# Two-layer token mixer with attention, retention, gated recurrence and routed expert MLPs

A Trainium2 kernel in Tile, and a series of changes to it. Each change is traced through the code, then its result is given.

Each layer mixes tokens, and `mix_out` then projects the result, writes normalised rows to `h2d` and routes every token to two of 32 experts through tables of row indices and gates. `moe` runs the experts one after another: GpSimd gathers rows into four `hga`/`hgb` buffers, TensorE transposes and multiplies them, ScalarE and VectorE apply the gate, and GpSimd scatters weighted rows to `yd`. Expert weights stream in on the SP queue through the ring pools `ra`, `rb` and `rc` and, for `w2`, `s.rings`, paced by `s.marks`, `s.oxr1` and `gathers`. Rows past 64 of an expert run under a flag, and rows past 96 go to a `For_i` loop over up to 16 overflow columns, with `nov` read at run time. The framework derives waits from tile accesses, apart from the edges that `s.pace` adds and `tc.declare_no_dep` removes, and a tile's slot returns once all its accessors have finished.

## The kernel

This version passes the check below. Parts that the changes do not touch are left out, as marked.

~~~python
import math
from contextlib import ExitStack
import numpy as np
import concourse.bass as bass
import concourse.tile as tile
from concourse import mybir
F32 = mybir.dt.float32
F16 = mybir.dt.float16
BF = mybir.dt.bfloat16
I32 = mybir.dt.int32
AF = mybir.ActivationFunctionType
ALU = mybir.AluOpType
AX = mybir.AxisListType
PSUM = bass.MemoryType.PSUM
DRAM = bass.MemoryType.DRAM
D = 1024
NCTX = 256
NX = 512
NT = 768
SCALE = 128 ** -0.5
EPS = 1e-6
NE = 32
CAP = 96
NOV = 16
NCOL = NE + NOV
BIG = 1.0e6
WS = 2.0 ** 10
HS = 2.0 ** 5
YS = (2.0 ** 4, 2.0 ** 2)
UN = 1.0 / (WS * HS)
QS = 2.0 ** 4
PS = 2.0 ** 10
CONST_COLS = {}
def const_arrays():
    out = {}
    def put(group, name, a):
        a = np.asarray(a, np.float32)
        parts = out.setdefault(group, [])
        CONST_COLS[name] = (group, sum(p.shape[1] for p in parts), a.shape[1])
        parts.append(a)
    p = np.arange(128)
    rows = lambda a: np.tile(np.asarray(a)[None, :], (128, 1))
    put("ca", "ident", np.eye(128))
    put("cb", "ones", np.full((128, 128), 1.0 / 128))
    put("cb", "all1", np.ones((128, 32)))
    put("cb", "ltri", p[:, None] <= p[None, :])
    put("cb", "utri", p[:, None] >= p[None, :])
    prev = np.where(p[None, :] >= p[:, None], 0.0, -1e30)
    nxt = np.where(p[None, :] <= p[:, None], 0.0, -1e30)
    put("ce", "amask", np.concatenate([prev, np.zeros((128, 128)), nxt], 1))
    row = np.repeat(np.arange(8, dtype=np.float32), 64)
    col = np.tile(np.arange(64, dtype=np.float32), 8)
    inv = (10000.0 ** (-np.arange(0, 64, 2, dtype=np.float32) / 64)).astype(np.float32)
    ar = (row[:, None] * inv[None, :]).astype(np.float32)
    ac = (col[:, None] * inv[None, :]).astype(np.float32)
    put("ce", "ropec", UN * QS * np.concatenate([np.cos(ar), np.cos(ar), np.cos(ac), np.cos(ac)], 1).T)
    put("ce", "ropes", UN * QS * np.concatenate([-np.sin(ar), np.sin(ar), -np.sin(ac), np.sin(ac)], 1).T)
    put("cr", "p64", rows(p % 64))
    put("cr", "p32", rows(64 + p % 32))
    put("cr", "rank4", rows(4 - np.arange(4)))
    put("cr", "iota48", rows(np.arange(48)))
    put("cr", "capm", rows(CAP * np.arange(1, 9)))
    tok = p[:, None] + 128 * np.arange(6)[None, :]
    put("cr", "tok6", np.stack([tok + 1, tok + 1, tok + 1, tok + 1 + 768], 2).reshape(128, 24))
    put("cr", "tok4", np.stack([tok + 1, tok + 1, tok + 1, tok + 1 + 512], 2).reshape(128, 24))
    put("cr", "half", (p // 64)[:, None] - 2.0)
    put("cr", "quart", (p // 32)[:, None] - 4.0)
    return {k: np.ascontiguousarray(np.concatenate(v, 1)) for k, v in out.items()}
CONSTS = const_arrays()
class Kern:
    def __init__(s, ctx, tc, A):
        s.tc, s.nc, s.A, s.ctx = tc, tc.nc, A, ctx
        s.dbg = {k[4:]: v for k, v in A.items() if k.startswith("dbg_")}
        s.tog = 0
    def dump(s, name, view_out, tile_ap):
        if name in s.dbg:
            s.nc.gpsimd.dma_start(view_out(s.dbg[name]), tile_ap)
    def copy(s, out, in_, scale=None):
        s.tog ^= 1
        if s.tog:
            s.nc.scalar.activation(out, in_, AF.Copy, scale=1.0 if scale is None else scale)
        elif scale is None:
            s.nc.vector.tensor_copy(out, in_)
        else:
            s.nc.vector.tensor_scalar(out, in_, scale, None, op0=ALU.mult)
    def pool(s, name, bufs=1, side=None, psum=False):
        kw = dict(space=PSUM) if psum else {}
        return s.tc.tile_pool(name=name, bufs=bufs, side=side, reuse_waits="tile", **kw)
    def wtile(s, name):
        s.wn += 1
        r = s.rings[s.wn % len(s.rings)]
        return r.tile([128, 2048], F32, tag="w", name=name)
# ... lines 93 to 105 left out
    def wsplit(s, views, shape, pool, name="ws", raw=None, v=None, late=False):
# ... lines 107 to 109 left out
        hi = pool.tile([128, 2048], F16, tag=name + "h", name=name + "h").rearrange("p (a b) -> p a b", a=a)
        lo = pool.tile([128, 2048], F16, tag=name + "l", name=name + "l").rearrange("p (a b) -> p a b", a=a)
# ... lines 112 to 117 left out
        return hi, lo
    def mm(s, ps, lhsT, rhs, first, last):
        return s.nc.tensor.matmul(ps, lhsT, rhs, start=first, stop=last)
    def pace(s, ins, after, wait=True):
        cl = mybir.DependencyClass.Sync if wait else mybir.DependencyClass.NoSync
        s.tc.add_manual_dep(ins.ins, after.ins.name, mybir.DependencyInfo(cl, mybir.DependencyReason.DATA), reason="pace")
    def mm3(s, ps, L, R, f, first, last):
        fl, fr = f
        s.mm(ps, fl(L[0]), fr(R[0]), first, False)
        s.mm(ps, fl(L[0]), fr(R[1]), False, False)
        return s.mm(ps, fl(L[1]), fr(R[0]), False, last)
    def build(s):
# ... lines 130 to 133 left out
        s.dram = ctx.enter_context(tc.tile_pool(name="dram", bufs=1, space=DRAM))
        s.small = ctx.enter_context(s.pool("small", bufs=3))
        s.xres = s.dram.tile([NT, D], F32, name="xres")
        s.xmid = [s.dram.tile([NT, D], F32, name=f"xmid{i}") for i in range(2)]
        s.h2d = [s.dram.tile([NT, D], F32, name=f"h2d{i}") for i in range(2)]
        s.yd = [s.dram.tile([2 * NT, D], F32, name=f"yd{i}") for i in range(2)]
        s.modd = [[s.dram.tile([8, 512], F32, name=f"modd{l}_{g}") for g in range(3)] for l in range(2)]
# ... lines 141 to 147 left out
    def cload(s, group, pool, q):
        n = CONSTS[group].shape[1]
        t = pool.tile([128, n], F32, name="c" + group)
# ... lines 151 to 154 left out
    def consts(s, ps):
# ... lines 156 to 158 left out
        s.mhalf = s.const.tile([128, 8], F32, name="mhalf")
        nc.gpsimd.memset(s.mhalf, -0.5)
        rows = s.adap.tile([128, 128], F32, name="vrows")
# ... lines 162 to 170 left out
        s.vfm = s.const.tile([128, 128], F32, name="vfm")
        t = ps.tile([128, 512], F32, tag="g", name="vps")
        nc.tensor.transpose(t[:, :128], rows, s.ident)
        nc.vector.tensor_copy(s.vfm, t[:, :128])
        s.cT = s.adap.tile([128, 8, 2, 16], F32, name="cT")
        sc = s.adap.tile([128, 16], F32, name="silc")
# ... lines 177 to 180 left out
    def ada(s, l, g, ps):
        nc, A = s.nc, s.A
        def rows(dst, src, n):
            for j in range(n):
                nc.gpsimd.dma_start(dst[32 * j:32 * j + 32], src[:, j * 512:(j + 1) * 512].to_broadcast([32, 512]))
        ab = s.adap.tile([128, 512], F32, name="adab")
        rows(ab, A["ada_b"][l:l + 1, 2048 * g:2048 * g + 2048], 4)
        if g == 2:
            nb = s.adap.tile([128, 512], F32, name="adan")
            rows(nb, A["norm_w"][l, 1:2], 2)
        pt = ps.tile([128, 512], F32, tag="a", name="adaps")
# ... lines 192 to 197 left out
        m = s.adap.tile([128, 512], F32, name="modr")
        nc.vector.tensor_tensor(m, pt, ab, op=ALU.add)
        if g == 0:
            t = ps.tile([128, 512], F32, tag="a", name="modt")
            for cb in range(4):
                nc.tensor.transpose(t[:, cb * 128:(cb + 1) * 128], m[:, cb * 128:(cb + 1) * 128], s.ident)
            fm = s.const.tile([128, 2, 2, 8], F32, name=f"modfm{l}")
            tv = t.rearrange("p (cb part j r) -> p part j cb r", cb=4, part=2, j=2)
            nw = s.small.tile([128, 8], F32, name="nwh", bufs=1)
# ... lines 207 to 214 left out
        else:
# ... lines 216 to 218 left out
            t = ps.tile([128, 512], F32, tag="a", name="modt")
# ... lines 220 to 222 left out
            s.modr[l][g] = s.const.tile([128, 2 - l, 8], F32, name=f"modr{l}{g}")
# ... lines 224 to 226 left out
    def ada_half(s, hf, ps):
        nc, A = s.nc, s.A
        ab = s.adap.tile([128, 512], F32, tag=("adab", "adan")[hf], name="adah")
# ... lines 230 to 233 left out
        pt = ps.tile([128, 512], F32, tag="a", name="adaps")
# ... lines 235 to 244 left out
        m = s.adap.tile([128, 512], F32, tag="modr", name="modh")
        nc.vector.tensor_tensor(m, pt, ab, op=ALU.add)
        t = ps.tile([128, 512], F32, tag="a", name="modt")
        for cb in range(4):
            s.ada_end = nc.tensor.transpose(t[:, cb * 128:(cb + 1) * 128], m[:, cb * 128:(cb + 1) * 128], s.ident)
        if hf == 0:
            s.modfm[0] = s.const.tile([128, 2, 2, 8], F32, name="modfm0")
            s.nwh = s.small.tile([128, 8], F32, name="nwh", bufs=1)
# ... lines 253 to 255 left out
        u = s.small.tile([128, 2, 4, 2], F32, name="adau", bufs=2)
# ... lines 257 to 263 left out
    def ada_steps(s, ps, groups):
        for l, g in groups:
            yield from s.ada(l, g, ps)
    def mod_bc(s, l, part, st, pool, tag, q=None):
        t = pool.tile([128, D], F32, tag=tag, name=tag, bufs=1)
# ... lines 269 to 272 left out
    def rstd(s, xt, junk, eng=None):
        nc = s.nc
        ss = s.small.tile([128, 1], F32, name="ss", bufs=4)
        nc.scalar.activation(junk, xt, AF.Square, accum_out=ss)
        v = s.small.tile([128, 1], F32, name="vv", bufs=4)
        (eng or nc.vector).tensor_scalar(v, ss, 1.0 / D, EPS, op0=ALU.mult, op1=ALU.add)
        r = s.small.tile([128, 1], F32, name="rr", bufs=4)
        nc.gpsimd.tensor_tensor(r, v, s.mhalf[:, 0:1], op=ALU.pow)
        return r
    def transpose8(s, dst, src, ps, tag):
        for hf in range(2):
            t = ps.tile([128, 512], F32, tag=tag, name="tp")
# ... lines 285 to 297 left out
    def halves(s, pool, shape, name, bufs=1):
        return [pool.tile(shape, F16, tag=name + x, name=name + x, bufs=bufs) for x in "hl"]
    def split_to(s, dst, src, scale):
        s.nc.scalar.activation(dst[0], src, AF.Copy, scale=scale)
        s.nc.vector.scalar_tensor_tensor(dst[1], src, scale, dst[0], op0=ALU.mult, op1=ALU.subtract)
    def proj_fm(s, ps, w, c0, hT, t0, t1):
        p = ps.tile([128, 512], F32, tag="g", name="px")[:, :t1 - t0]
        for k in range(8):
            s.mm3(p, w, hT, (lambda a: a[:, k, c0:c0 + 128], lambda a: a[:, k, t0:t1]), k == 0, k == 7)
        return p
    def proj_tm(s, ps, hT, t, ws, n):
        p = ps.tile([128, 512], F32, tag="g", name="pv")[:, :n]
# ... lines 310 to 313 left out
    def even(s):
        nc, tc, A = s.nc, s.tc, s.A
        with ExitStack() as es:
# ... lines 317 to 319 left out
            class PS:
                def tile(_, shape, dt, tag, name):
                    return psp.tile(shape, dt, tag=tag, name=name, bufs={"g": 2, "s": 3, "t": 1, "o": 1, "a": 1}[tag])
# ... lines 323 to 332 left out
            xnT = st_.tile([128, 8, NT], F32, name="xnT", bufs=1)
# ... lines 334 to 338 left out
            def x_tile(i, t):
                xt = st_.tile([128, D], F32, name="xt", bufs=5)
# ... lines 341 to 360 left out
            sink = s.const.tile([128, 2, 4], F32, name="sink")
            nc.sync.dma_start(sink[:, 0], A["att_sink"].to_broadcast([128, 4]))
            lg = s.const.tile([128, 8], F32, name="lg")
# ... lines 364 to 367 left out
            def rope(dst, px):
                rot = wk.tile([128, 512], F32, name="rot")
# ... lines 370 to 373 left out
                t1 = wk.tile([128, 512], F32, name="t1")
# ... lines 375 to 377 left out
            def roped(w, c0, dst):
                rope([x[:, NCTX:] for x in dst], s.proj_fm(ps, w, c0, hT, NCTX, NT))
                s.split_to([x[:, :NCTX] for x in dst], s.proj_fm(ps, w, c0, hT, 0, NCTX), UN * QS)
# ... lines 381 to 398 left out
            lgx = s.const.tile([128, 3, 4], F32, name="lgx")
# ... lines 400 to 402 left out
            dl = ph.tile([128, 896], F32, name="dl")
# ... lines 404 to 410 left out
            for h in range(4):
# ... lines 412 to 422 left out
                gt = wk.tile([128, 1280], F32, tag="gt", name="gt")
# ... lines 424 to 433 left out
                    def last():
                        wo[1] = [s.wsplit(None, [4, 512], pool, f"wo{a}1", v=raws[a], late=True) for a in range(2)]
# ... lines 436 to 440 left out
    def attend(s, g, b, aq, ak, av, y, sink, wk, ps):
# ... lines 442 to 444 left out
        mx = s.small.tile([128, 2, 2], F32, name="amx")
        sb = wk.tile([128, 2, 640], F32, tag="A", name="asb")
        pc = ps.tile([128, 512], F32, tag="s", name="spc")
        for hh in range(2):
            qb = lambda a: a[:, hh, b * 128:(b + 1) * 128]
            s.mm3(pc[:, hh * 256:hh * 256 + 256], aq, ak, (qb, lambda a: a[:, g, :NCTX]), True, True)
            if nl:
                sp = ps.tile([128, 512], F32, tag="s", name="sp")
# ... lines 453 to 460 left out
        ng = s.small.tile([128, 2], F32, name="ang")
        sc = SCALE / QS ** 2
        nc.vector.scalar_tensor_tensor(ng, mx[:, :, 1], -sc, sink[:, 1, 2 * g:2 * g + 2], op0=ALU.mult, op1=ALU.min)
        es = s.small.tile([128, 2], F32, name="aes")
        nc.vector.tensor_tensor(es, ng, sink[:, 0, 2 * g:2 * g + 2], op=ALU.add)
        nc.scalar.activation(es, es, AF.Exp)
        sm = s.small.tile([128, 2, 2], F32, name="asm")
# ... lines 468 to 474 left out
        den = s.small.tile([128, 2], F32, name="aden")
# ... lines 476 to 482 left out
        pt = wk.tile([128, 2, 5, 256], F16, tag="gt", name="apt")
        pt = [pt[:, 0], pt[:, 1]]
        for i0 in range(0, len(kbs), 2):
            m_ = min(2, len(kbs) - i0)
            tp = ps.tile([128, 512], F32, tag="t", name="atp")
# ... lines 488 to 492 left out
        o = ps.tile([128, 512], F32, tag="o", name="ao")
# ... lines 494 to 497 left out
    def retain(s, h, qk, v, gt, y, lg, lgx, dl, wk, ps, step, last):
        nc = s.nc
        strips = wk.tile([128, 1536], F32, tag="A", name="strips")
# ... lines 501 to 507 left out
        e1 = wk.tile([128, 2, 128], F32, name="e1", bufs=1)
# ... lines 509 to 516 left out
        for ctx_, q0, n, tiles, tag in ((0, NCTX, NX, (0, 1, 2, 3, 4, 5), "o"), (1, 0, NCTX, (0, 1), "t")):
            o = ps.tile([128, 512], F32, tag=tag, name="ro")[:, :n]
            for i, J in enumerate(tiles):
                sp = ps.tile([128, 512], F32, tag="s", name="rs")[:, :n]
# ... lines 521 to 526 left out
                a = wk.tile([128, 512], F32, name="t1")[:, :n]
# ... lines 528 to 533 left out
            sq = wk.tile([128, 512], F32, name="t1")[:, :n]
            nc.scalar.activation(sq, o, AF.Square, scale=QS ** -2)
            ms = ps.tile([128, 512], F32, tag="s", name="rms")[:, :n]
# ... lines 537 to 543 left out
        for q0, n, o, sq in parts:
            nc.scalar.activation(sq, sq, AF.Exp, scale=-0.5)
            t = wk.tile([128, 512], F32, name="rot")[:, :n]
# ... lines 547 to 549 left out
    def src_rows(s, l, t):
        A = s.A
# ... lines 552 to 554 left out
    def wo_load(s, w_out, a, b):
        wv = w_out.rearrange("(k p) n -> p k n", p=128)
        return s.wload(wv[:, a * 4:a * 4 + 4, b * 512:(b + 1) * 512], [4, 512])
    def route_prep(s, l, streams, ps, tag):
# ... lines 559 to 565 left out
        for st in streams:
            V.tensor_tensor(q, wge, s.modr[l][1][:, st][:, :, None].to_broadcast([128, 8, 36]), op=ALU.mult)
            V.tensor_reduce(red, q.rearrange("p k n -> p n k"), axis=AX.X, op=ALU.add)
            lb = ps.tile([128, 512], F32, tag=tag, name="lb")[:, :36]
            s.mm(lb, s.C["ones"], red, True, True)
            s.bgm[st] = s.const.tile([128, 36], F32, tag="bgm", name="bgm", bufs=2)
            V.scalar_tensor_tensor(s.bgm[st], lb, 128.0, bge, op0=ALU.mult, op1=ALU.add)
    def mix_out(s, l, y, yc0, wo, tiles, ks, ps, tags):
        nc, tc, A = s.nc, s.tc, s.A
        T = len(tiles)
        un = 1.0 / (WS * YS[l])
        with ExitStack() as es:
            R = s.route_state(l, T)
            with ExitStack() as es2:
                bp = es2.enter_context(s.pool(f"mob{l}"))
                wk = es2.enter_context(s.pool(f"mow{l}", bufs=2))
                R["tags"] = tags
                wge = bp.tile([128, 8, 36], F32, name="wge")
                nc.gpsimd.dma_start(wge, A["wge"][l])
                s.marks, xrs = [], {}
                order = [(0, 0), (1, 0), (0, 1), (1, 1)] + [(n, b) for n in range(2, T) for b in range(2)]
                for j, (n, b) in enumerate(order):
                    t = tiles[n]
                    i, c0, st = t - (6 - T), t * 128 - yc0, int(t < 2)
                    if b == 0:
                        if n == 0 or st != int(tiles[n - 1] < 2):
                            m2, m4, m3 = [s.mod_bc(l, part, st, bp, f"m{part}") for part in (2, 4, 3)]
                        xrs[n] = wk.tile([128, D], F32, name="oxr")
                        i_ = nc.sync.dma_start(xrs[n], s.src_rows(l, t))
                        if n == 1:
                            s.oxr1 = i_
                    xr = xrs[n]
                    p = ps.tile([128, 512], F32, tag=tags["po"][j % 3], name="po")
                    for k in ks:
                        mark = s.mm3(p, y, wo[b][k // 4], (lambda a: a[:, k, c0:c0 + 128], lambda a: a[:, k % 4]),
                                     k == ks[0], k == ks[-1])
                    c = slice(b * 512, (b + 1) * 512)
                    nc.vector.scalar_tensor_tensor(p, p, un, m2[:, c], op0=ALU.mult, op1=ALU.mult)
                    nc.vector.tensor_tensor(xr[:, c], xr[:, c], p, op=ALU.add)
                    if b == 0:
                        continue
                    s.marks.append(mark)
                    nc.gpsimd.dma_start(s.xmid[l][t * 128:(t + 1) * 128], xr)
                    xT = wk.tile([128, 8, 128], F32, name="oxT", bufs=1)
                    for hf in range(2):
                        tp = ps.tile([128, 512], F32, tag=tags["tp"], name="tp")
                        for k in range(4 * hf, 4 * hf + 4):
                            nc.tensor.transpose(tp[:, k % 4 * 128:k % 4 * 128 + 128], xr[:, k * 128:(k + 1) * 128], s.ident)
                        f4 = s.modr[l][2][:, st, 4 * hf:4 * hf + 4, None].to_broadcast([128, 4, 128])
                        nc.vector.tensor_tensor(xT[:, 4 * hf:4 * hf + 4], tp.rearrange("p (c n) -> p c n", c=4), f4, op=ALU.mult)
                    lp = ps.tile([128, 512], F32, tag=tags["lp"], name="lp")
                    for k in range(8):
                        s.mm(lp[:, :36], xT[:, k], wge[:, k], k == 0, k == 7)
                    r = s.rstd(xr, wk.tile([128, D], BF, tag="r12", name="ojk", bufs=1))
                    h2 = wk.tile([128, D], F32, name="oh2", bufs=1)
                    nc.vector.scalar_tensor_tensor(h2, xr, r, m4, op0=ALU.mult, op1=ALU.mult)
                    hp = wk.tile([128, D], F32, name="ohp", bufs=1)
                    nc.vector.tensor_tensor(hp.rearrange("q (k p) -> q p k", k=8), h2.rearrange("q (p k) -> q p k", k=8),
                                            m3.rearrange("q (p k) -> q p k", k=8), op=ALU.add)
                    nc.gpsimd.dma_start(s.h2d[l][i * 128:(i + 1) * 128], hp)
                    s.route_tile(R, n, i, lp, r, s.bgm[st], wk, ps)
                s.tables(R, ps, wk)
    def route_state(s, l, T):
        nc = s.nc
        c = lambda shape, nm, dt=F32: s.const.tile(shape, dt, tag=nm, name=f"{nm}{l}")
        R = dict(l=l, T=T, oh=c([128, T, 2, 32], "roh"), pos=c([128, T, 2], "rpos"), gate=c([128, T, 2], "rgate"),
                 cb=c([128, 2 * T + 1, 32], "rcb", BF), tab=[])
        nc.gpsimd.memset(R["cb"][:, T], 0.0)
        if l == 0:
            s.tri = s.const.tile([128, 2, 128], BF, name="tri")
            nc.gpsimd.tensor_tensor(s.tri[:, 0], s.C["ltri"], s.ident, op=ALU.subtract)
            nc.gpsimd.memset(s.tri[:, 1], 1.0)
        s.R = R
        return R
    def route_tile(s, R, m, i, lp, r, bgm, wk, ps):
        nc, V, C = s.nc, s.nc.vector, s.C
        T = R["T"]
        oh, pos, gate, cb = R["oh"][:, i], R["pos"][:, i], R["gate"][:, i], R["cb"]
        n = [0]
        def tl(shape, dt=F32, bufs=2):
            n[0] += 1
            return wk.tile(shape, dt, name=f"r{n[0]}", bufs=bufs)
        L = tl([128, 36])
        V.scalar_tensor_tensor(L, lp[:, :36], r, bgm, op0=ALU.mult, op1=ALU.add)
        G, E = L[:, 0:4], L[:, 4:36]
        gm = tl([128, 4])
        V.tensor_reduce(gm[:, 0:1], G, axis=AX.X, op=ALU.max)
        c = tl([128, 4])
        V.scalar_tensor_tensor(c, G, gm[:, 0:1], C["rank4"], op0=ALU.is_equal, op1=ALU.mult)
        V.tensor_reduce(gm[:, 1:2], c, axis=AX.X, op=ALU.max)
        V.tensor_scalar(c, c, gm[:, 1:2], None, op0=ALU.is_equal)
        V.tensor_scalar(c, c, 1.0, 1e30, op0=ALU.subtract, op1=ALU.mult)
        em = tl([128, 4, 8])
        V.tensor_tensor(em, E.rearrange("p (g e) -> p g e", g=4), c[:, :, None].to_broadcast([128, 4, 8]), op=ALU.add)
        em = em.rearrange("p g e -> p (g e)")
        m8 = tl([128, 8])
        V.max(out=m8, in_=em)
        i8 = tl([128, 8], mybir.dt.uint32)
        V.max_index(out=i8, in_max=m8, in_values=em)
        f2 = tl([128, 2])
        V.tensor_copy(f2, i8[:, 0:2])
        for k in range(2):
            V.tensor_scalar(oh[:, k], C["iota48"][:, 0:32], f2[:, k:k + 1], None, op0=ALU.is_equal)
        V.tensor_tensor(cb[:, m], oh[:, 0], oh[:, 1], op=ALU.add)
        V.tensor_tensor(cb[:, T + 1 + m], cb[:, T + m], cb[:, m], op=ALU.add)
        pp = ps.tile([128, 512], F32, tag=R["tags"]["lp"], name="pp")[:, :32]
        s.mm(pp, s.tri[:, 0], cb[:, m], True, False)
        s.mm(pp, s.tri[:, 1], cb[:, T + m], False, True)
        jk = tl([128, 2, 32])
        for k in range(2):
            V.scalar_tensor_tensor(jk[:, k], pp, 1.0, oh[:, k], op0=ALU.mult, op1=ALU.mult, accum_out=pos[:, k:k + 1])
        tv = C["tok6" if T == 6 else "tok4"][:, 4 * i:4 * i + 4]
        rhs = tl([128, 2, 3, 32], bufs=1)
        for k in range(2):
            for j in range(2):
                V.tensor_scalar(rhs[:, k, j], oh[:, k], tv[:, 2 * k + j:2 * k + j + 1], None, op0=ALU.mult)
        gs = tl([128, 4])
        V.tensor_scalar(gs[:, 0:1], gm[:, 0:1], -1.0, None, op0=ALU.mult)
        eg = tl([128, 4])
        nc.scalar.activation(eg, G, AF.Exp, bias=gs[:, 0:1], accum_out=gs[:, 1:2])
        V.tensor_tensor(gs[:, 2:3], m8[:, 1:2], m8[:, 0:1], op=ALU.subtract)
        nc.scalar.activation(gs[:, 2:3], gs[:, 2:3], AF.Exp)
        V.tensor_scalar(gs[:, 3:4], gs[:, 2:3], 1.0, gs[:, 1:2], op0=ALU.add, op1=ALU.mult)
        V.reciprocal(gate[:, 0:1], gs[:, 3:4])
        V.tensor_tensor(gate[:, 1:2], gs[:, 2:3], gate[:, 0:1], op=ALU.mult)
        for k in range(2):
            V.tensor_scalar(rhs[:, k, 2], oh[:, k], gate[:, k:k + 1], None, op0=ALU.mult)
        if m == 0:
            R["ps"] = [ps.tile([128, 512], F32, tag=t, name="tab" + t)[:, :96] for t in R["tags"]["tab"]]
        sl = tl([128, 2, 2, 128], bufs=1)
        for g, nm in enumerate(("p64", "p32")):
            for k in range(2):
                V.tensor_scalar(sl[:, g, k], C[nm], pos[:, k:k + 1], None, op0=ALU.is_equal)
                s.mm(R["ps"][g], sl[:, g, k], rhs[:, k].rearrange("p a b -> p (a b)"), m == 0 and k == 0, m == T - 1 and k == 1)
    def table(s, R, tp, g, n, wk, name):
        nc, V = s.nc, s.nc.vector
        tv = tp.rearrange("p (a b) -> p a b", a=3)
        mul, half = ((2.0, "half"), (4.0, "quart"))[g]
        z = wk.tile([128, 2, n], F32, tag="r8" if name == "m" else "tz" + name, name="tz" + name, bufs=2 if name == "m" else 1)
        V.tensor_scalar(z, tv[:, 0:2], 0.0, BIG, op0=ALU.is_equal, op1=ALU.mult)
        u = wk.tile([128, 2, n], F32, tag="r8" if name == "m" else "tu" + name, name="tu" + name, bufs=2 if name == "m" else 1)
        V.tensor_scalar(u, tv[:, 0:2], mul, s.C[half], op0=ALU.mult, op1=ALU.add)
        ix = s.const.tile([128, 2, n], I32, name=f"ix{name}{g}{R['l']}")
        V.tensor_tensor(ix, u, z, op=ALU.add)
        gt = s.const.tile([128, n], F32, name=f"gt{name}{g}{R['l']}")
        nc.scalar.activation(gt, tv[:, 2], AF.Copy)
        return ix, gt
    def tables(s, R, ps, wk):
        R["tab"] = [s.table(R, R["ps"][g], g, 32, wk, "m") for g in range(2)]
        T = R["T"]
        pp = ps.tile([128, 512], F32, tag=R["tags"]["lp"], name="cnt")[:, :32]
        s.mm(pp, s.tri[:, 1], R["cb"][:, 2 * T], True, True)
        R["tot"] = s.const.tile([128, 32], F32, tag="tot", name=f"tot{R['l']}")
        s.nc.vector.tensor_copy(R["tot"], pp)
        R["fl"] = s.const.tile([128, 32], I32, tag="fl", name=f"fl{R['l']}")
        s.nc.vector.tensor_scalar(R["fl"], R["tot"], 64.0, None, op0=ALU.is_gt)
    def overflow(s, R, mp, bank):
        nc, V, C = s.nc, s.nc.vector, s.C
        T, l = R["T"], R["l"]
        J = 2 * T
        n = [0]
        def tl(shape, dt=F32):
            n[0] += 1
            return mp.tile(shape, dt, name=f"o{n[0]}")
        def tt(o, a, b, op):
            V.tensor_tensor(o, a, b, op=op)
# ... lines 732 to 734 left out
        ge = tl([128, J, 8])
        tt(ge, pkf[:, :, None].to_broadcast([128, J, 8]), C["capm"][:, None, :].to_broadcast([128, J, 8]), ALU.is_ge)
        jj = tl([128, J])
        V.tensor_reduce(jj, ge, axis=AX.X, op=ALU.add)
        slot = tl([128, J])
        V.scalar_tensor_tensor(slot, jj, -float(CAP), pkf, op0=ALU.mult, op1=ALU.add)
        oe = tl([128, 32, 8])
        tt(oe, tot[:, :, None].to_broadcast([128, 32, 8]), C["capm"][:, None, :].to_broadcast([128, 32, 8]), ALU.is_gt)
        ov = tl([128, 3, 32])
        V.tensor_reduce(ov[:, 0], oe, axis=AX.X, op=ALU.add)
# ... lines 745 to 754 left out
        oi = s.const.tile([128, NOV + 1], I32, name=f"oi{l}")
# ... lines 756 to 765 left out
        o16 = tl([128, J, NOV])
        tt(o16, C["iota48"][:, None, 1:NOV + 1].to_broadcast([128, J, NOV]), oc[:, :, None].to_broadcast([128, J, NOV]),
           ALU.is_equal)
        rhs = tl([128, J, 3, NOV])
        tv = C["tok6" if T == 6 else "tok4"][:, :4 * T].rearrange("p (j a) -> p j a", a=2)
        for i in range(2):
            tt(rhs[:, :, i], o16, tv[:, :, i:i + 1].to_broadcast([128, J, NOV]), ALU.mult)
        gf = R["gate"].rearrange("p t k -> p (t k)")
        tt(rhs[:, :, 2], o16, gf[:, :, None].to_broadcast([128, J, NOV]), ALU.mult)
        R["otab"] = []
        for g, nm in enumerate(("p64", "p32")):
            sl = mp.tile([128, J, 128], F32, name="osl")
            tt(sl, C[nm][:, None, :].to_broadcast([128, J, 128]), slot[:, :, None].to_broadcast([128, J, 128]), ALU.is_equal)
            tp = bank[:, 128 + 128 * g:128 + 128 * g + 3 * NOV]
            for j in range(J):
                s.mm(tp, sl[:, j], rhs[:, j].rearrange("p a b -> p (a b)"), j == 0, j == J - 1)
            R["otab"].append(s.table(R, tp, g, NOV, mp, f"o{g}"))
        R["oi"] = oi
    def moe(s, l):
# ... lines 785 to 788 left out
        w2 = A["moe_w2"][l].rearrange("e (k p) n -> e p k n", p=128)
        hv = [s.h2d[l][:ntok].rearrange("t (h n) -> (t h) n", h=m) for m in (2, 4)]
        yv = [s.yd[l][:2 * ntok].rearrange("t (h n) -> (t h) n", h=m) for m in (2, 4)]
        with ExitStack() as es:
            rb = es.enter_context(s.pool(f"ringb{l}", bufs=(2, 3)[l], side="right"))
            ra = es.enter_context(s.pool(f"ringa{l}", bufs=4, side="right"))
            rc = es.enter_context(s.pool(f"ringc{l}", side="right")) if l == 0 else rb
            mp = es.enter_context(s.pool(f"moe{l}"))
            wk = es.enter_context(s.pool(f"moew{l}", bufs=2))
            pst = es.enter_context(s.pool(f"moet{l}", bufs=2, psum=True))
            psa = es.enter_context(s.pool(f"moea{l}", bufs=3, psum=True))
            pso = es.enter_context(s.pool(f"moeo{l}", psum=True))
            psy = es.enter_context(s.pool(f"moey{l}", bufs=2, psum=True))
            NG = 4
            hg = []
            for i in range(NG):
                a = mp.tile([128, 512], F32, name=f"hga{i}")
                b = mp.tile([128, 256], F32, name=f"hgb{i}")
                nc.gpsimd.memset(a, 0.0)
                nc.gpsimd.memset(b, 0.0)
                hg.append((a, b))
            scat, turn, chain, gathers = [], [0], [], []
            ahead = [-1, -1, -2, -2] + [[0, 0, 1, 1, 2, 2, 3, 3, 5, 5], [0, 0, 0, 1, 1, 1, 2, 2, 3, 3]][l]
            def columns(e):
                return [(ix[:, 0, e:e + 1], ix[:, 1, e:e + 1], gt[:, e:e + 1]) for ix, gt in s.R["tab"]]
            def gather(e, cols):
                for g, m in ((0, 2), (1, 4)):
                    i = nc.gpsimd.indirect_dma_start(
                        out=hg[e % NG][g], out_offset=None, in_=hv[g],
                        in_offset=bass.IndirectOffsetOnAxis(ap=cols[g][0], axis=0),
                        bounds_check=ntok * m - 1, oob_is_err=False)
                    if e in (0, 1):
                        tc.keep_in_program_order(i)
                    gathers.append(i)
            def scatter(yt, cols, g):
                m = (2, 4)[g]
                i = nc.gpsimd.indirect_dma_start(
                    out=yv[g], out_offset=bass.IndirectOffsetOnAxis(ap=cols[g][1], axis=0),
                    in_=yt, in_offset=None, bounds_check=2 * ntok * m - 1, oob_is_err=False)
                for j in (scat if len(scat) < 2 * NE else scat[:2 * NE - 2] + scat[2 * NE:]):
                    tc.declare_no_dep(i.ins, j.ins, reason="other rows")
                scat.append(i)
            def at(wv, e, k0, k1):
                if isinstance(e, int):
                    return wv[e, :, k0:k1]
                return wv[bass.ds(e, 1), :, k0:k1].rearrange("a p k n -> (a p) k n")
            def wdma(e, dst, src):
                x = nc.sync.dma_start(dst, src)
                if isinstance(e, int):
                    if chain:
                        s.pace(x, chain[-1], False)
                    if len(chain) < len(ahead):
                        if ahead[len(chain)] >= 0:
                            s.pace(x, s.marks[ahead[len(chain)]])
                        elif ahead[len(chain)] == -2:
                            s.pace(x, s.oxr1, True)
                    elif len(chain) < len(ahead) + 2:
                        s.pace(x, gathers[3])
                    chain.append(x)
            def load13(e):
                r = []
                for a in range(2):
                    t = (ra, ra, ra, ra, rb, rb, rc)[turn[0] % 7].tile([128, 2, 4, 512], F32, name="mw")
                    turn[0] += 1
                    for i, wv in enumerate((w1, w3)):
                        wdma(e, t[:, i], at(wv, e, 4 * a, 4 * a + 4))
                    r.append(t)
                return r
            def load2(e):
                r = [s.wtile("mw").rearrange("p (a b) -> p a b", a=2) for _ in range(2)]
                for a in range(2):
                    wdma(e, r[a], at(w2, e, 2 * a, 2 * a + 2))
                return r
            def xpose(e, g):
                n = (4, 2)[g]
                x = wk.tile([128, n, 128], F32, name="xa" if g == 0 else "xb")
                t = pst.tile([128, 512], F32, tag="t", name="xt")
                for c in range(n):
                    i = nc.tensor.transpose(t[:, c * 128:(c + 1) * 128], hg[e % NG][g][:, c * 128:(c + 1) * 128], s.ident)
                    if e < 2:
                        tc.keep_in_program_order(i)
                v = t[:, :n * 128].rearrange("p (c n) -> p c n", c=n)
                if g == 0:
                    nc.scalar.activation(x, v, AF.Copy)
                else:
                    nc.vector.tensor_copy(x, v)
                return x
            zero = mp.tile([128, 256], BF, name="zero")
            nc.gpsimd.memset(zero, 0.0)
            def when(e, work, out):
                if e not in flag:
                    flag[e] = nc.values_load(s.R["fl"][0:1, e:e + 1], engines=[mybir.EngineType.PE], min_val=0, max_val=1)
                with tc.If(flag[e] > 0) as c:
                    work()
                with c.Else():
                    s.mm(out[:, :256], zero[:, :128], zero, True, True)
            def up_a(w, x):
                pa = psa.tile([128, 512], F32, tag="a", name="pa")
                for k in range(8):
                    wt = w[k // 4][:, :, k % 4]
                    for h in range(2):
                        s.mm(pa[64 * h:64 * h + 64], x[:, k % 4, 64 * (k // 4):64 * (k // 4) + 64],
                             wt[:, :, h * 256:h * 256 + 256], k == 0, k == 7)
                return pa
            def up_b(pb, w, x):
                for k in range(8):
                    wt = w[k // 4][:, :, k % 4]
                    for q in range(4):
                        s.mm(pb[32 * q:32 * q + 32, :256], x[:, k % 2, 32 * (k // 2):32 * (k // 2) + 32],
                             wt[:, :, q * 128:q * 128 + 128], k == 0, k == 7)
            def gate(g, p, c0, n):
                nc.scalar.activation(g[:, c0:c0 + n], p[:, :n], AF.Silu)
                nc.vector.tensor_tensor(g[:, c0:c0 + n], g[:, c0:c0 + n], p[:, n:2 * n], op=ALU.mult)
            def gxpose(g):
                t = pst.tile([128, 512], F32, tag="t", name="gt")
                for c in range(3):
                    nc.tensor.transpose(t[:, c * 128:(c + 1) * 128], g[:, c * 128:(c + 1) * 128], s.ident)
                gT = wk.tile([128, 384], F32, name="gT")
                nc.vector.tensor_copy(gT, t[:, :384])
                return gT
            def down_a(w, gT, cols):
                ya = psy.tile([128, 512], F32, tag="y", name="ya")
# ... lines 911 to 915 left out
                sa = wk.tile([128, 512], F32, name="sa")
# ... lines 917 to 921 left out
            def down_b(yb, w, gT):
                for f in range(4):
                    wt = w[f // 2][:, f % 2]
                    for q in range(4):
                        s.mm(yb[32 * q:32 * q + 32, :256], gT[:, 256 + 32 * f:288 + 32 * f], wt[:, q * 256:q * 256 + 256], f == 0, f == 3)
            def tail_b(yb, cols):
                sb = wk.tile([128, 256], F32, name="sb")
                if l == 0:
                    nc.vector.tensor_scalar(sb, yb[:, :256], cols[1][2], None, op0=ALU.mult)
                else:
                    nc.vector.scalar_tensor_tensor(sb, yb[:, :256], cols[1][2], m5b, op0=ALU.mult, op1=ALU.mult)
                scatter(sb, cols, 1)
            pbt = lambda: psa.tile([128, 512], F32, tag="a", name="pb")
            ybt = lambda: psy.tile([128, 512], F32, tag="y", name="yb")
            flag = {}
            gather(0, columns(0))
            gather(1, columns(1))
            if l == 1:
                m5a, m5b = mp.tile([128, 512], F32, name="m5a"), mp.tile([128, 256], F32, name="m5b")
                for t, m in ((m5a, 2), (m5b, 4)):
                    n = D // m
                    for i in range(m):
                        src = s.modd[1][2][4 + 2 * (i * n // 512):5 + 2 * (i * n // 512), i * n % 512:i * n % 512 + n]
                        s.pace(nc.gpsimd.dma_start(t[128 // m * i:128 // m * (i + 1)], src.to_broadcast([128 // m, n])), gathers[3], False)
            w2t = [load2(0), load2(1)]
            w13 = [load13(0), load13(1), load13(2)]
            xs = {0: [xpose(0, 0), xpose(0, 1)]}
            g, pb, yb, gT = {}, {}, {}, {}
            for e in range(NE + 1):
# ... lines 951 to 957 left out
                if e:
# ... lines 959 to 965 left out
                if e < NE:
                    g[e] = wk.tile([128, 384], F32, name="gg")
# ... lines 968 to 972 left out
                if e < NE:
                    pb[e] = pbt()
                    when(e, lambda: up_b(pb[e], w13[e], xs[e][1]), pb[e])
                if e:
                    yb[e - 1] = ybt()
                    when(e - 1, lambda: down_b(yb[e - 1], w2t[e - 1], gT[e - 1]), yb[e - 1])
                if e == 8:
                    s.overflow(s.R, mp, pso.tile([128, 512], F32, name="ov"))
                if e == 16:
                    nov = nc.values_load(s.R["oi"][0:1, NOV:NOV + 1], min_val=0, max_val=NOV)
            tail_b(yb[NE - 1], columns(NE - 1))
            if l == 1:
                big = lambda pool: pool.tile([128, 2, 4, 512], F32, name="mw").rearrange("p a b c -> p (a b c)")
                fin = s.final_load(big(ra), big(ra))
            else:
                s.vraw = s.vload(0)
            with tc.For_i(0, nov, 1) as o:
                cols = []
                for ix, gt in s.R["otab"]:
                    c = wk.tile([128, 2], I32, name="ocol")
                    nc.vector.tensor_copy(c[:, 0:1], ix[:, 0, bass.ds(o, 1)])
                    nc.vector.tensor_copy(c[:, 1:2], ix[:, 1, bass.ds(o, 1)])
                    g = wk.tile([128, 1], F32, name="ogate")
                    nc.vector.tensor_copy(g, gt[:, bass.ds(o, 1)])
                    cols.append((c[:, 0:1], c[:, 1:2], g))
                e = nc.values_load(s.R["oi"][0:1, bass.ds(o, 1)], engines=[mybir.EngineType.SP], min_val=0, max_val=NE - 1)
                gather(NE, cols)
                w, wd = load13(e), load2(e)
# ... lines 1001 to 1003 left out
                gg = wk.tile([128, 384], F32, name="gg")
# ... lines 1005 to 1013 left out
    def combine_load(s, l, t, wk, ntok):
        nc = s.nc
        r = [wk.tile([128, D], F32, name=n, bufs=b) for n, b in (("cxm", 3), ("cy0", 3), ("cy1", 3))]
# ... lines 1017 to 1020 left out
        return r
    def combine(s, tiles, m5=None, eng=None, pin=False):
        nc = s.nc
        xm, y0, y1 = tiles
# ... lines 1025 to 1033 left out
    def vload(s, b):
        win = s.A["od_w_in"][0].rearrange("(k p) n -> p k n", p=128)
        return [s.wload(win[:, 4 * a:4 * a + 4, 3072 + 512 * b:3584 + 512 * b], [4, 512]) for a in range(2)]
    def odd(s):
        nc, tc, A = s.nc, s.tc, s.A
        V = nc.vector
        with ExitStack() as es:
# ... lines 1041 to 1043 left out
            class PS:
                def tile(_, shape, dt, tag, name):
                    return psp.tile(shape, dt, tag=tag, name=name, bufs={"g": 3, "s": 2, "t": 2, "o": 1}[tag])
# ... lines 1047 to 1052 left out
            v = ph.tile([128, 6, D], F32, name="ov")
            fm = s.modfm[1]
            with s.pool("odstage", bufs=2) as st_:
# ... lines 1056 to 1064 left out
                for t in range(6):
# ... lines 1066 to 1071 left out
                    xn = st_.tile([128, D], F32, name="xn")
                    r = s.rstd(xt, xn)
                    nc.scalar.activation(xn, xt, AF.Copy, scale=r)
                    for hf in range(2):
                        tp = ps.tile([128, 512], F32, tag="t", name="tp")
# ... lines 1077 to 1079 left out
                        h32 = st_.tile([128, 4, 128], F32, name="h32")
# ... lines 1081 to 1089 left out
            lb = ph.tile([128, 7, 8], F32, name="lb")
# ... lines 1091 to 1101 left out
            rst = ph.tile([128, 6, 128], F32, name="rst")
# ... lines 1103 to 1105 left out
            for h in range(8):
                def wpair(c0, c1):
                    return s.wsplit([win[:, :, c + h * 128:c + h * 128 + 128] for c in (c0, c1)], [8, 256], pw)
# ... lines 1109 to 1115 left out
                sg = wk.tile([128, 2, NT], F32, name="sig", bufs=2)
# ... lines 1117 to 1119 left out
                gs = wk.tile([128, NX], F32, name="gs", bufs=2)
# ... lines 1121 to 1123 left out
                q = wk.tile([128, NX], F32, name="q", bufs=2)
# ... lines 1125 to 1129 left out
                    def last():
                        wo[1] = [s.wsplit(None, [4, 512], pool, f"wo{a}1", v=raws[a], late=True) for a in range(2)]
# ... lines 1132 to 1135 left out
    def hgrn(s, h, q, sg, gs, v, y, lb, wk, ps, last):
        nc = s.nc
        V = nc.vector
        R2 = range(2)
        lf = wk.tile([128, 2, NT], F32, tag="lk", name="lf")
# ... lines 1141 to 1143 left out
        a = wk.tile([128, 2, NT], F32, name="a")
# ... lines 1145 to 1147 left out
        kp = wk.tile([128, 2, NT], F32, tag="lk", name="kp")
        ge = wk.tile([128, 2, 6], F32, name="ge", bufs=2)
# ... lines 1150 to 1159 left out
        qp = wk.tile([128, 2, NX], F32, name="qp")
        nc.scalar.activation(qp, al, AF.Exp)
        V.tensor_tensor(qp, qp, q2, op=ALU.mult)
        eq = wk.tile([128, 2, 1024], F32, name="eq")
        ek = wk.tile([128, 2, 1024], F32, name="ek")
        def sides(d, n):
            hn = n // 2
            return (slice(hn, n), slice(0, hn), hn - 1) if d == 0 else (slice(0, hn), slice(hn, n), hn)
# ... lines 1168 to 1192 left out
        sps = [ps.tile([128, 512], F32, tag="s", name="hs") for d in R2]
# ... lines 1194 to 1209 left out
        for d in R2:
            sp = sps[d]
            am = wk.tile([128, 4, 128], F32, tag="am", name="am", bufs=2)
# ... lines 1213 to 1215 left out
            kt = wk.tile([128, 5, 128], F32, name="kt", bufs=1)
            for i0, m in ((0, 4), (4, 1)):
                tp = ps.tile([128, 512], F32, tag="t", name="ktp")
# ... lines 1219 to 1222 left out
            S = wk.tile([128, 5, 128], F32, name="S", bufs=2)
            for i in range(5):
                t = order[i]
                u = ps.tile([128, 512], F32, tag="t", name="u")[:, :128]
# ... lines 1227 to 1235 left out
        o = ps.tile([128, 512], F32, tag="o", name="ho")
# ... lines 1237 to 1241 left out
        sq = wk.tile([128, 512], F32, tag="am", name="hsq", bufs=2)
        nc.scalar.activation(sq, o, AF.Square)
        ms = ps.tile([128, 512], F32, tag="s", name="hms")
# ... lines 1245 to 1250 left out
        s.split_to([x[:, h] for x in y], gs, 0.5 * UN * YS[1])
    def final_load(s, a, b):
        q = s.nc.sync
        xm = a.rearrange("p (t d) -> p t d", t=4)
        for t in range(4):
            q.dma_start(xm[:, t], s.xmid[1][(t + 2) * 128:(t + 3) * 128])
        fw = b[:, D:2 * D]
        q.dma_start(fw, s.A["final_norm_w"].rearrange("(a d) -> a d", a=1).to_broadcast([128, D]))
        return xm, fw
    def final(s, fin, a, b, c):
        nc = s.nc
        xm, fw = fin
# ... lines 1263 to 1276 left out
def body(tc, A):
    with ExitStack() as ctx:
        Kern(ctx, tc, A).build()
_INS = ['x', 'c', 'ctx', 'c_ctx', 'ada_w', 'ada_b', 'norm_w', 'final_norm_w', 'ev_w_in', 'ev_w_out', 'ret_decay_raw',
# ... lines 1281 to 1287 left out
def kernel(**inputs):
# ... lines 1289 to 1295 left out
    for k, a in arrays.items():
        A[k[3:]] = nc.dram_tensor(k, a.shape, mybir.dt.from_np(a.dtype), kind="ExternalInput").ap()
    A["out"] = nc.dram_tensor("out0", (1, NX, D), F32, kind="ExternalOutput").ap()
# ... lines 1299 to 1303 left out
~~~

## The check

Each version is built for the chip and then run in the instruction-level simulator with its race detector on. The run must end, and the outputs must be finite and agree with the reference within bounds. A version can fail by a data race (a PSUM bank conflict among them), a semaphore race, a deadlock, NaN or inf, wrong values, a read of memory that it has not written, or a refusal by the build. The simulator fills memory that was never written with NaN and refuses most reads of bytes that still belong to an earlier tile. Tile gives a tile its slot at its first write; tiles of one tag take their slots in the order in which the code first writes them, while other ready work may be reordered; a deadlock over slots is found when the kernel is built.

## Change 1, to the kernel above

~~~diff
--- before.py
+++ after.py
@@ -804,11 +804,11 @@
             for i in range(NG):
                 a = mp.tile([128, 512], F32, name=f"hga{i}")
                 b = mp.tile([128, 256], F32, name=f"hgb{i}")
-                nc.gpsimd.memset(a, 0.0)
-                nc.gpsimd.memset(b, 0.0)
+                for t, w in ((a, 512), (b, 256)):
+                    nc.scalar.activation(t, s.mhalf[:, 0:1].to_broadcast([128, w]), AF.Copy, scale=0.0)
                 hg.append((a, b))
             scat, turn, chain, gathers = [], [0], [], []
-            ahead = [-1, -1, -2, -2] + [[0, 0, 1, 1, 2, 2, 3, 3, 5, 5], [0, 0, 0, 1, 1, 1, 2, 2, 3, 3]][l]
+            ahead = [-1, -1, -2, -2] + [[0, 0, 1, 1, 2, 2, 3, 3, 5, 5, 5, 5], [0, 0, 0, 1, 1, 1, 3, 3, 3, 3, 3, 3]][l]
             def columns(e):
                 return [(ix[:, 0, e:e + 1], ix[:, 1, e:e + 1], gt[:, e:e + 1]) for ix, gt in s.R["tab"]]
             def gather(e, cols):
@@ -983,7 +983,7 @@
             tail_b(yb[NE - 1], columns(NE - 1))
             if l == 1:
                 big = lambda pool: pool.tile([128, 2, 4, 512], F32, name="mw").rearrange("p a b c -> p (a b c)")
-                fin = s.final_load(big(ra), big(ra))
+                fin = s.final_load(big(rb), big(rb))
             else:
                 s.vraw = s.vload(0)
             with tc.For_i(0, nov, 1) as o:
~~~

The change zeroes the `hga`/`hgb` buffers with a scaled ScalarE copy of `mhalf` instead of GpSimd memsets, lengthens `ahead` by two entries, and places the `final_load` tiles in `rb`. Two things are to be checked: whether `rb` and `ra` have enough free slots for `fin` and the overflow loop's `load13` together, and whether every `s.marks` index in `ahead` exists for its layer.

`load13` makes two tiles per call, and `w13` holds one call for each of the 32 experts, so `turn[0]` is 64 when the overflow loop is built. Its tiles take indices 64 % 7 = 1 and 65 % 7 = 2, both `ra`. In layer 1 `ra` has four slots, and `rb`, which is also `rc`, has three. `fin` takes two of `rb` and the loop two of `ra`. The older tiles there are freed by expert matmuls that need nothing from `fin` or the loop, so every request is met.

`mix_out` appends one mark per tile at `b == 1`: six in layer 0, and four in layer 1, where NX is four tiles. The largest indices are 5 and 3, so all exist. The 16 entries cover 4 copies of `load2` and 12 of `load13`; the next two copies use `gathers[3]`, appended by the second `gather`.

`mhalf` holds -0.5, so the copy scaled by 0.0 writes a finite zero over all 512 and 256 columns before the tracked write by `gather`.

Verdict: it passes the check.

Result: the version passed the check.

## Change 2, to the kernel above

~~~diff
--- before.py
+++ after.py
@@ -23,6 +23,7 @@
 CAP = 96
 NOV = 16
 NCOL = NE + NOV
+NF = 8
 BIG = 1.0e6
 WS = 2.0 ** 10
 HS = 2.0 ** 5
@@ -67,6 +68,11 @@
     put("cr", "quart", (p // 32)[:, None] - 4.0)
     return {k: np.ascontiguousarray(np.concatenate(v, 1)) for k, v in out.items()}
 CONSTS = const_arrays()
+class Pinned:
+    def __init__(s, tc, eng):
+        s.tc, s.eng = tc, eng
+    def __getattr__(s, name):
+        return lambda *a, **k: s.tc.keep_in_program_order(getattr(s.eng, name)(*a, **k))
 class Kern:
     def __init__(s, ctx, tc, A):
         s.tc, s.nc, s.A, s.ctx = tc, tc.nc, A, ctx
@@ -720,7 +726,8 @@
         R["fl"] = s.const.tile([128, 32], I32, tag="fl", name=f"fl{R['l']}")
         s.nc.vector.tensor_scalar(R["fl"], R["tot"], 64.0, None, op0=ALU.is_gt)
     def overflow(s, R, mp, bank):
-        nc, V, C = s.nc, s.nc.vector, s.C
+        nc, C = s.nc, s.C
+        V = Pinned(s.tc, s.nc.vector)
         T, l = R["T"], R["l"]
         J = 2 * T
         n = [0]
@@ -778,7 +785,9 @@
             tt(sl, C[nm][:, None, :].to_broadcast([128, J, 128]), slot[:, :, None].to_broadcast([128, J, 128]), ALU.is_equal)
             tp = bank[:, 128 + 128 * g:128 + 128 * g + 3 * NOV]
             for j in range(J):
-                s.mm(tp, sl[:, j], rhs[:, j].rearrange("p a b -> p (a b)"), j == 0, j == J - 1)
+                i = s.mm(tp, sl[:, j], rhs[:, j].rearrange("p a b -> p (a b)"), j == 0, j == J - 1)
+                if j == 0:
+                    s.tc.keep_in_program_order(i)
             R["otab"].append(s.table(R, tp, g, NOV, mp, f"o{g}"))
         R["oi"] = oi
     def moe(s, l):
@@ -791,8 +800,9 @@
         yv = [s.yd[l][:2 * ntok].rearrange("t (h n) -> (t h) n", h=m) for m in (2, 4)]
         with ExitStack() as es:
             rb = es.enter_context(s.pool(f"ringb{l}", bufs=(2, 3)[l], side="right"))
-            ra = es.enter_context(s.pool(f"ringa{l}", bufs=4, side="right"))
-            rc = es.enter_context(s.pool(f"ringc{l}", side="right")) if l == 0 else rb
+            ra = es.enter_context(s.pool(f"ringa{l}", bufs=(4, 3)[l], side="right"))
+            rc = es.enter_context(s.pool(f"ringc{l}", bufs=2, side="right"))
+            ring = [ra] * (4, 3)[l] + [rb] * (2, 3)[l]
             mp = es.enter_context(s.pool(f"moe{l}"))
             wk = es.enter_context(s.pool(f"moew{l}", bufs=2))
             pst = es.enter_context(s.pool(f"moet{l}", bufs=2, psum=True))
@@ -807,8 +817,8 @@
                 nc.gpsimd.memset(a, 0.0)
                 nc.gpsimd.memset(b, 0.0)
                 hg.append((a, b))
-            scat, turn, chain, gathers = [], [0], [], []
-            ahead = [-1, -1, -2, -2] + [[0, 0, 1, 1, 2, 2, 3, 3, 5, 5], [0, 0, 0, 1, 1, 1, 2, 2, 3, 3]][l]
+            scat, turn, chain, gathers = [], [0, 0], [], []
+            ahead = [-1, -1, -2, -2] + [[0, 0, 1, 1, 2, 2, 3, 3, 5, 5, 5, 5], [0, 0, 0, 1, 1, 1, 3, 3, 3, 3, 3, 3]][l]
             def columns(e):
                 return [(ix[:, 0, e:e + 1], ix[:, 1, e:e + 1], gt[:, e:e + 1]) for ix, gt in s.R["tab"]]
             def gather(e, cols):
@@ -848,14 +858,16 @@
             def load13(e):
                 r = []
                 for a in range(2):
-                    t = (ra, ra, ra, ra, rb, rb, rc)[turn[0] % 7].tile([128, 2, 4, 512], F32, name="mw")
+                    t = ring[turn[0] % 6].tile([128, 2, 4, 512], F32, name="mw")
                     turn[0] += 1
                     for i, wv in enumerate((w1, w3)):
                         wdma(e, t[:, i], at(wv, e, 4 * a, 4 * a + 4))
                     r.append(t)
                 return r
             def load2(e):
-                r = [s.wtile("mw").rearrange("p (a b) -> p a b", a=2) for _ in range(2)]
+                r = [(rc if turn[1] % 3 == 2 else s.rings[0]).tile([128, 2048], F32, tag="w", name="mw").rearrange("p (a b) -> p a b", a=2)
+                     for _ in range(2)]
+                turn[1] += 1
                 for a in range(2):
                     wdma(e, r[a], at(w2, e, 2 * a, 2 * a + 2))
                 return r
@@ -876,8 +888,6 @@
             zero = mp.tile([128, 256], BF, name="zero")
             nc.gpsimd.memset(zero, 0.0)
             def when(e, work, out):
-                if e not in flag:
-                    flag[e] = nc.values_load(s.R["fl"][0:1, e:e + 1], engines=[mybir.EngineType.PE], min_val=0, max_val=1)
                 with tc.If(flag[e] > 0) as c:
                     work()
                 with c.Else():
@@ -934,6 +944,14 @@
             pbt = lambda: psa.tile([128, 512], F32, tag="a", name="pb")
             ybt = lambda: psy.tile([128, 512], F32, tag="y", name="yb")
             flag = {}
+            def load_flags(e):
+                ins, v = nc.values_load_multi_w_load_instructions(
+                    s.R["fl"][0:1, e:e + NF], engines=[mybir.EngineType.PE], min_val=0, max_val=1,
+                    skip_runtime_bounds_check_because="the result of a comparison")
+                if e:
+                    for i in ins:
+                        tc.keep_in_program_order(i)
+                flag.update({e + i: x for i, x in enumerate(v)})
             gather(0, columns(0))
             gather(1, columns(1))
             if l == 1:
@@ -955,6 +973,8 @@
                         w13.append(load13(e + 2))
                     if e > 1:
                         w2t.append(load2(e))
+                    if e % NF == 0:
+                        load_flags(e)
                 if e:
                     gate(g[e - 1], pb[e - 1], 256, 128)
                 if e < NE:
@@ -976,14 +996,14 @@
                 if e:
                     yb[e - 1] = ybt()
                     when(e - 1, lambda: down_b(yb[e - 1], w2t[e - 1], gT[e - 1]), yb[e - 1])
-                if e == 8:
+                if e == 20:
                     s.overflow(s.R, mp, pso.tile([128, 512], F32, name="ov"))
-                if e == 16:
+                if e == 27:
                     nov = nc.values_load(s.R["oi"][0:1, NOV:NOV + 1], min_val=0, max_val=NOV)
             tail_b(yb[NE - 1], columns(NE - 1))
             if l == 1:
                 big = lambda pool: pool.tile([128, 2, 4, 512], F32, name="mw").rearrange("p a b c -> p (a b c)")
-                fin = s.final_load(big(ra), big(ra))
+                fin = s.final_load(big(rb), big(rb))
             else:
                 s.vraw = s.vload(0)
             with tc.For_i(0, nov, 1) as o:
~~~

The change re-sizes the weight rings, gives `load2` slots in `rc`, batches flag loads, pins overflow work and runs it later, and moves `fin` to `rb`. Two things are to be checked: whether the overflow loop's two `load13` tiles find free slots while `fin` holds two of `rb`, and whether `load_flags` supplies each `flag[e]` before `when` tests it.

In layer 1 `ring` is three `ra` and three `rb`, and `load13` takes `ring[turn[0] % 6]`. The 32 experts use two tiles each, so `turn[0]` is 64 at the overflow loop. 64 % 6 = 4 and 65 % 6 = 5, and both entries are `rb`, which has three slots. Before the loop, `s.final_load(big(rb), big(rb))` has taken two of them.

Those two stay held: `final` unpacks `fin`, and the result it forms needs rows that the loop still scatters. The loop block is one unit and needs two `rb` slots to start, while 3 - 2 = 1 is free. A second slot comes only when `final` has read `fin`; `final` waits for the loop; the loop waits for the slot. The circle is closed and the build stops there.

`load_flags` runs at e = 0, 8, 16 and 24, ahead of the `when` calls of those iterations. `flag.update` adds eight keys each time and drops none, so keys 0 to 31 are all present when tested. That place holds; the slots decide.

Verdict: it deadlocks.

Result: the version deadlocked.

~~~text
DeadlockException: Deadlock detected!
Tile mw_17380 (needed by I-17342, BassTileLoopBlock from kernel.py::1009) is waiting for a slot of tag 'mw' (without tag= or offset=, a tile's tag is its name) of pool 'ringb1' (bufs=3); only 2 of that tag's slots are held (by mw_17335, mw_17336), but this control-flow block can't start until as many are free as its body uses.
If the tiles on a line above must be live at the same time, raise bufs= for their tag or give some of them another tag.
  line 1319, in kernel: with tile.TileContext(nc) as tc:
~~~

## Change 3, on top of change 1

~~~diff
--- before.py
+++ after.py
@@ -791,8 +791,9 @@
         yv = [s.yd[l][:2 * ntok].rearrange("t (h n) -> (t h) n", h=m) for m in (2, 4)]
         with ExitStack() as es:
             rb = es.enter_context(s.pool(f"ringb{l}", bufs=(2, 3)[l], side="right"))
-            ra = es.enter_context(s.pool(f"ringa{l}", bufs=4, side="right"))
-            rc = es.enter_context(s.pool(f"ringc{l}", side="right")) if l == 0 else rb
+            ra = es.enter_context(s.pool(f"ringa{l}", bufs=(4, 3)[l], side="right"))
+            rc = es.enter_context(s.pool(f"ringc{l}", side="right"))
+            ring = [ra] * (4, 3)[l] + [rb] * (2, 3)[l] + [rc]
             mp = es.enter_context(s.pool(f"moe{l}"))
             wk = es.enter_context(s.pool(f"moew{l}", bufs=2))
             pst = es.enter_context(s.pool(f"moet{l}", bufs=2, psum=True))
@@ -848,7 +849,7 @@
             def load13(e):
                 r = []
                 for a in range(2):
-                    t = (ra, ra, ra, ra, rb, rb, rc)[turn[0] % 7].tile([128, 2, 4, 512], F32, name="mw")
+                    t = ring[turn[0] % 7].tile([128, 2, 4, 512], F32, name="mw")
                     turn[0] += 1
                     for i, wv in enumerate((w1, w3)):
                         wdma(e, t[:, i], at(wv, e, 4 * a, 4 * a + 4))
~~~

The change gives the second layer its own one-slot `rc`, cuts its `ra` to three slots, and makes `load13` take pools from a seven-entry `ring` list. Two things are to be checked: whether `ring` visits each pool as often per turn as it has slots, and whether the overflow loop's `load13` tiles fit beside the two `fin` tiles in `rb`.

In layer 0 `ring` lists four `ra`, two `rb` and one `rc`, and the pools have 4, 2 and 1 slots. In layer 1 it lists three `ra`, three `rb` and one `rc`, for pools of 3, 3 and 1. With `turn[0] % 7` each pool is therefore asked once per slot in every seven tiles. A tile reuses the slot of the tile seven turns before it, which belongs to an expert three or four earlier, and that expert's matmuls do not need the new weights. Visits and slots agree. Layer 1 still has seven slots in all, as in the version it starts from.

Thirty-two experts at two tiles each leave `turn[0]` at 64. The overflow loop takes indices 64 % 7 = 1 and 65 % 7 = 2, which in layer 1 are both `ra`. `fin` holds two of the three `rb` slots and none of `ra`. The last tiles in `ra` belong to experts 28, 29 and 31, and their matmuls finish without the loop. All three `ra` slots are then free, and the loop block, which needs two, can start.

Verdict: it passes the check.

Result: the version passed the check.

## Change 4, to the kernel above

~~~diff
--- before.py
+++ after.py
@@ -791,8 +791,9 @@
         yv = [s.yd[l][:2 * ntok].rearrange("t (h n) -> (t h) n", h=m) for m in (2, 4)]
         with ExitStack() as es:
             rb = es.enter_context(s.pool(f"ringb{l}", bufs=(2, 3)[l], side="right"))
-            ra = es.enter_context(s.pool(f"ringa{l}", bufs=4, side="right"))
-            rc = es.enter_context(s.pool(f"ringc{l}", side="right")) if l == 0 else rb
+            ra = es.enter_context(s.pool(f"ringa{l}", bufs=(4, 3)[l], side="right"))
+            rc = es.enter_context(s.pool(f"ringc{l}", side="right"))
+            ring = [ra] * (4, 3)[l] + [rb] * (2, 3)[l] + [rc]
             mp = es.enter_context(s.pool(f"moe{l}"))
             wk = es.enter_context(s.pool(f"moew{l}", bufs=2))
             pst = es.enter_context(s.pool(f"moet{l}", bufs=2, psum=True))
~~~

The change cuts the second layer's `ra` to three slots, gives it a separate `rc`, and defines a `ring` list, while `load13` keeps its existing tuple of pools. Two things are to be checked: whether `ra` can hold both `fin` tiles and the overflow loop's `load13` tiles at once, and whether the first three `load13` calls can get their `ra` slots without a circular wait.

`load13` still takes `(ra, ra, ra, ra, rb, rb, rc)[turn[0] % 7]`, and nothing reads `ring`. In layer 1 `ra` now has three slots. The 32 experts use 64 tiles, so the overflow loop takes indices 64 % 7 = 1 and 65 % 7 = 2: both `ra`. Before it, `s.final_load(big(ra), big(ra))` takes two `ra` slots, and they stay held because `final` reads `fin` for a result that needs the rows the loop scatters.

The loop block is one unit and must have two `ra` slots free to start; 3 - 2 = 1 is free. The next slot comes when `final` has read `fin`, `final` waits for the loop, and the loop waits for the slot. Four tiles are asked of three slots, and the build finds the circle.

The first three `load13` calls use turns 0 to 5: four tiles of `ra`, two of `rb`. The fourth `ra` tile, expert 1's second, waits for expert 0's up matmuls on turn 0's tile. Those need turns 0 and 1 and gathered rows, all independent of it. This is a delay without a circle, so the fault is at the loop.

Verdict: it deadlocks.

Result: the version deadlocked.

~~~text
DeadlockException: Deadlock detected!
Tile mw_17884 (needed by I-17846, BassTileLoopBlock from kernel.py::990) is waiting for a slot of tag 'mw' (without tag= or offset=, a tile's tag is its name) of pool 'ringa1' (bufs=3); only 2 of that tag's slots are held (by mw_17839, mw_17840), but this control-flow block can't start until as many are free as its body uses.
If the tiles on a line above must be live at the same time, raise bufs= for their tag or give some of them another tag.
  line 1300, in kernel: with tile.TileContext(nc) as tc:
~~~

## Change 5, to the kernel above

~~~diff
--- before.py
+++ after.py
@@ -582,6 +582,9 @@
                 R["tags"] = tags
                 wge = bp.tile([128, 8, 36], F32, name="wge")
                 nc.gpsimd.dma_start(wge, A["wge"][l])
+                wgm = [wge, bp.tile([128, 8, 36], F32, name="wgm") if l == 0 else None]
+                for st in range(1 - l, -1, -1):
+                    nc.vector.tensor_tensor(wgm[st], wge, s.modr[l][2][:, st, :, None].to_broadcast([128, 8, 36]), op=ALU.mult)
                 s.marks, xrs = [], {}
                 order = [(0, 0), (1, 0), (0, 1), (1, 1)] + [(n, b) for n in range(2, T) for b in range(2)]
                 for j, (n, b) in enumerate(order):
~~~

The change adds a `wgm` list in `mix_out` and fills it with `wge` multiplied by `modr`, the stream-0 product being written into `wge` itself. Two things are to be checked: whether the router logits in `lp` carry the `modr` factor of their own stream exactly once, and whether the stream-1 product reads `wge` before the stream-0 product overwrites it.

For layer 0, `range(1 - l, -1, -1)` gives `st` = 1 and then 0; for layer 1 only 0. `wgm[0]` is `wge` itself, so in both layers the last product leaves `wge` multiplied by stream 0's `s.modr[l][2]`. The logits still come from `s.mm(lp[:, :36], xT[:, k], wge[:, k], k == 0, k == 7)`, and `xT` is still written as `tp` times `f4`, which is `s.modr[l][2][:, st, ...]`. A stream-0 token thus has the factor twice in every channel. A stream-1 token has its own factor and also that of stream 0. Neither has just its own factor once.

The stream-1 product does read `wge` before the stream-0 product writes it: the code issues it first, and the write after a read of the same tile is tracked. That place holds, but nothing reads `wgm[1]`.

`route_tile` forms `L` from `lp * r + bgm`. From `L` come the group, the two experts through `V.max_index`, and both gates. Tokens go to other experts with other weights, so the output is finite and wrong, with no race to report.

Verdict: it gives wrong values.

Result: the version gave wrong values.

~~~text
output 0 (1, 512, 1024): relative error 1.204e-01 (under 2e-2 is asked for); farthest at (0, 377, 802): 20.8941593170166 for -5.85317325592041
~~~

## Change 6, on top of change 3

~~~diff
--- before.py
+++ after.py
@@ -582,6 +582,9 @@
                 R["tags"] = tags
                 wge = bp.tile([128, 8, 36], F32, name="wge")
                 nc.gpsimd.dma_start(wge, A["wge"][l])
+                wgm = [wge, bp.tile([128, 8, 36], F32, name="wgm") if l == 0 else None]
+                for st in range(1 - l, -1, -1):
+                    nc.vector.tensor_tensor(wgm[st], wge, s.modr[l][2][:, st, :, None].to_broadcast([128, 8, 36]), op=ALU.mult)
                 s.marks, xrs = [], {}
                 order = [(0, 0), (1, 0), (0, 1), (1, 1)] + [(n, b) for n in range(2, T) for b in range(2)]
                 for j, (n, b) in enumerate(order):
@@ -611,19 +614,28 @@
                         tp = ps.tile([128, 512], F32, tag=tags["tp"], name="tp")
                         for k in range(4 * hf, 4 * hf + 4):
                             nc.tensor.transpose(tp[:, k % 4 * 128:k % 4 * 128 + 128], xr[:, k * 128:(k + 1) * 128], s.ident)
-                        f4 = s.modr[l][2][:, st, 4 * hf:4 * hf + 4, None].to_broadcast([128, 4, 128])
-                        nc.vector.tensor_tensor(xT[:, 4 * hf:4 * hf + 4], tp.rearrange("p (c n) -> p c n", c=4), f4, op=ALU.mult)
+                        t4 = tp.rearrange("p (c n) -> p c n", c=4)
+                        if hf == 0:
+                            nc.scalar.activation(xT[:, :4], t4, AF.Copy)
+                        else:
+                            nc.vector.tensor_copy(xT[:, 4:], t4)
                     lp = ps.tile([128, 512], F32, tag=tags["lp"], name="lp")
                     for k in range(8):
-                        s.mm(lp[:, :36], xT[:, k], wge[:, k], k == 0, k == 7)
+                        s.mm(lp[:, :36], xT[:, k], wgm[st][:, k], k == 0, k == 7)
                     r = s.rstd(xr, wk.tile([128, D], BF, tag="r12", name="ojk", bufs=1))
                     h2 = wk.tile([128, D], F32, name="oh2", bufs=1)
-                    nc.vector.scalar_tensor_tensor(h2, xr, r, m4, op0=ALU.mult, op1=ALU.mult)
+                    pin = tc.keep_in_program_order if n == T - 1 else lambda i: i
+                    pin(nc.vector.tensor_tensor(h2, xr, m4, op=ALU.mult))
                     hp = wk.tile([128, D], F32, name="ohp", bufs=1)
-                    nc.vector.tensor_tensor(hp.rearrange("q (k p) -> q p k", k=8), h2.rearrange("q (p k) -> q p k", k=8),
-                                            m3.rearrange("q (p k) -> q p k", k=8), op=ALU.add)
-                    nc.gpsimd.dma_start(s.h2d[l][i * 128:(i + 1) * 128], hp)
+                    def h2_rows():
+                        pin(nc.vector.scalar_tensor_tensor(hp.rearrange("q (k p) -> q p k", k=8), h2.rearrange("q (p k) -> q p k", k=8),
+                                                           r, m3.rearrange("q (p k) -> q p k", k=8), op0=ALU.mult, op1=ALU.add))
+                        nc.gpsimd.dma_start(s.h2d[l][i * 128:(i + 1) * 128], hp)
+                    if n == T - 1:
+                        h2_rows()
                     s.route_tile(R, n, i, lp, r, s.bgm[st], wk, ps)
+                    if n < T - 1:
+                        h2_rows()
                 s.tables(R, ps, wk)
     def route_state(s, l, T):
         nc = s.nc
@@ -984,7 +996,7 @@
             tail_b(yb[NE - 1], columns(NE - 1))
             if l == 1:
                 big = lambda pool: pool.tile([128, 2, 4, 512], F32, name="mw").rearrange("p a b c -> p (a b c)")
-                fin = s.final_load(big(rb), big(rb))
+                fin = s.final_load(big(ra), big(ra))
             else:
                 s.vraw = s.vload(0)
             with tc.For_i(0, nov, 1) as o:
~~~

The change moves the router's `modr` factor from `xT` into `wgm`, applies `r` later in the `hp` computation, reorders `h2_rows` around `route_tile`, and places `fin` in `ra`. Two things are to be checked: whether each stream's logits use `wge` scaled once by its own `modr`, and whether `ra` has slots for `fin` and the overflow loop's `load13` tiles together.

In layer 0 the loop over `st` runs 1 and then 0, so the stream-1 product reads plain `wge` before the stream-0 product overwrites it, and that order is tracked. In layer 1 only stream 0 exists. `xT` is now a plain copy of `tp`, and the matmul reads `wgm[st]`, so each logit has its own factor once. `h2` is `xr * m4`, and `h2_rows` forms `h2 * r + m3`, the same rows, up to rounding, as in the version it starts from. This place holds.

In layer 1 `ring` is three `ra`, three `rb`, one `rc`. The 32 experts leave `turn[0]` at 64, so the overflow loop takes entries 64 % 7 = 1 and 65 % 7 = 2, both `ra`. `s.final_load(big(ra), big(ra))` has already taken two of the three `ra` slots, and `final` reads them for a result that needs the loop's scattered rows.

The loop block needs two `ra` slots to start and 3 - 2 = 1 is free. The missing slot waits for `final`, `final` waits for the loop, and the loop waits for the slot. The build finds this circle.

Verdict: it deadlocks.

Result: the version deadlocked.

~~~text
DeadlockException: Deadlock detected!
Tile mw_17888 (needed by I-17850, BassTileLoopBlock from kernel.py::1002) is waiting for a slot of tag 'mw' (without tag= or offset=, a tile's tag is its name) of pool 'ringa1' (bufs=3); only 2 of that tag's slots are held (by mw_17843, mw_17844), but this control-flow block can't start until as many are free as its body uses.
If the tiles on a line above must be live at the same time, raise bufs= for their tag or give some of them another tag.
  line 1312, in kernel: with tile.TileContext(nc) as tc:
~~~
